# A change to a kernel

A Trainium2 kernel in raw Bass. Each change is traced through the code before it is run; then its result is given, and at the end why.

## The inputs

From the reference program:

~~~python
D_MODEL = 1024
BATCH = 1
SEQ = 512
DEPTH = 2
RET_HEADS = 4
RET_QK_DIM = 128
RET_V_DIM = 256
RET_QK_W = RET_HEADS * RET_QK_DIM
RET_V_W = RET_HEADS * RET_V_DIM
RET_CHUNK = 128
ROPE_BASE = 10000.0
POOL_WINDOWS = (2, 4, 8, 16)
POOL_GROUPS = 4
POOL_GROUP_DIM = D_MODEL // 8
POOL_W = POOL_GROUPS * POOL_GROUP_DIM
N_BRANCH = 2
IN_W = 2 * RET_QK_W + 2 * RET_V_W + POOL_W + N_BRANCH * D_MODEL
IN_SPLITS = (RET_QK_W, 2 * RET_QK_W, 2 * RET_QK_W + RET_V_W, 2 * RET_QK_W + 2 * RET_V_W,
             2 * RET_QK_W + 2 * RET_V_W + POOL_W, 2 * RET_QK_W + 2 * RET_V_W + POOL_W + D_MODEL)
N_EXPERTS = 16
N_GROUPS = 4
EXPERTS_PER_GROUP = N_EXPERTS // N_GROUPS
TOP_K = 2
D_EXPERT = D_MODEL // 2
MOE_BLOCK = 256
EPS = 1e-6
kernel_name = "hybrid_retention_pool_grouped_moe_adaln"
_drawn_inputs = setup_inputs
def setup_inputs(seed: int = 0) -> dict:
    key = jax.random.key(seed)
    ks = jax.random.split(key, 20)
    f32 = jnp.float32
    nrm = lambda k, shape, sc: jax.random.normal(k, shape, f32) * sc
    return {
        "x": nrm(ks[0], (BATCH, SEQ, D_MODEL), 1.0),
        "c": nrm(ks[1], (BATCH, D_MODEL), 1.0),
        "w_ada": nrm(ks[2], (DEPTH, D_MODEL, 6 * D_MODEL), 0.5 * D_MODEL ** -0.5),
        "b_ada": nrm(ks[3], (DEPTH, 6 * D_MODEL), 0.02),
        "norm1_g": 1.0 + nrm(ks[4], (DEPTH, D_MODEL), 0.02),
        "norm2_g": 1.0 + nrm(ks[5], (DEPTH, D_MODEL), 0.02),
        "w_in": nrm(ks[6], (DEPTH, D_MODEL, IN_W), D_MODEL ** -0.5),
        "w_ret_o": nrm(ks[7], (DEPTH, RET_V_W, D_MODEL), RET_V_W ** -0.5),
        "pool_w": nrm(ks[8], (DEPTH, POOL_GROUPS, POOL_GROUP_DIM, POOL_GROUP_DIM), POOL_GROUP_DIM ** -0.5),
        "pool_scale": 1.0 + nrm(ks[9], (DEPTH, POOL_W), 0.1),
        "w_pool_o": nrm(ks[10], (DEPTH, POOL_W, D_MODEL), POOL_W ** -0.5),
        "w_out": nrm(ks[11], (DEPTH, D_MODEL, D_MODEL), D_MODEL ** -0.5),
        "w_router": nrm(ks[12], (D_MODEL, N_EXPERTS), D_MODEL ** -0.5),
        "b_router": nrm(ks[13], (N_EXPERTS,), 0.01),
        "w_e_gate": nrm(ks[14], (DEPTH, N_EXPERTS, D_MODEL, D_EXPERT), D_MODEL ** -0.5),
        "w_e_up": nrm(ks[15], (DEPTH, N_EXPERTS, D_MODEL, D_EXPERT), D_MODEL ** -0.5),
        "w_e_down": nrm(ks[16], (DEPTH, N_EXPERTS, D_EXPERT, D_MODEL), D_EXPERT ** -0.5),
        "final_g": 1.0 + nrm(ks[17], (D_MODEL,), 0.02),
    }
def setup_inputs(seed=0):
    import zlib
    import numpy as np
    out = dict(_drawn_inputs(seed))
    spreads = {}
    factors = {}
    for name, (base, spread) in spreads.items():
        noise = np.random.default_rng([zlib.crc32(name.encode()), seed]).standard_normal(out[name].shape)
        drawn = base * np.exp(spread * noise) if base else spread * noise
        out[name] = __import__('jax').numpy.asarray(drawn.astype(out[name].dtype))
    for name, factor in factors.items():
        out[name] = (out[name] * factor).astype(out[name].dtype)
    return out
~~~

## The kernel

This version passes the check below. Parts that the changes do not touch are left out, as marked.

~~~python
from contextlib import ExitStack
import numpy as np
import concourse.bass as bass
from concourse import mybir
F32 = mybir.dt.float32
F32R = mybir.dt.float32r
I32 = mybir.dt.int32
ALU = mybir.AluOpType
ACT = mybir.ActivationFunctionType
AX = mybir.AxisListType.X
P = 128
D = 1024
T = 512
DEPTH = 2
NT = T // P
# ... lines 16 to 19 left out
NE = 16
NG = 4
EPS = 1e-6
CAP = 128
LEVELS = T // CAP
XG_SLOTS = 4
NOV = 2 * T // CAP - 1
GROUPS = [("q", 4), ("k", 4), ("v0", 4), ("v1", 4), ("u", 4), ("g0", 4), ("g1", 4), ("ap0", 4), ("ar0", 4),
# ... lines 28 to 33 left out
MIX = sum(n for _, n in GROUPS)
EXP = 12
PROD = MIX + EXP * NE
NADA = 12
ADA_PIECES = 4
RAW_SLOTS = 8
W_SLOTS = 4
PRE = 4 * ADA_PIECES
RAW_MIX = MIX + NADA * ADA_PIECES
# ... lines 43 to 91 left out
def constants():
# ... lines 93 to 101 left out
    put("iota", np.tile(i, (P, 1)))
    diag, diag0, off = np.zeros((P, 4, P)), np.zeros((P, 4, 16)), np.zeros((P, 4, 16))
    for g, w in enumerate(WINDOWS):
        a = np.zeros((2 * P, 2 * P))
        for s in range(2 * P):
            lo = max(s + 1 - w, 0)
# ... lines 108 to 130 left out
def build(nc, w, x_in, c_in, consts, rotary, ada_rows, pool_w, pool_scale, final_g, out):
    mod = nc.dram_tensor("mod_rows", (DEPTH * NADA, 512), F32, kind="Internal").ap()
    x_state = nc.dram_tensor("x_state", (P, NT * D), F32, kind="Internal").ap()
    h_rows = nc.dram_tensor("h_rows", (2 * T, D), F32, kind="Internal").ap()
    y_rows = nc.dram_tensor("y_rows", (2 * T, D), F32, kind="Internal").ap()
    h_tiles = h_rows.rearrange("(j t p) d -> t p j d", j=2, t=NT)
    y_tiles = y_rows.rearrange("(j t p) d -> t p j d", j=2, t=NT)
    with ExitStack() as ctx:
        def sem(name):
            return ctx.enter_context(nc.semaphore(name))
# ... lines 141 to 145 left out
        def sb(name, shape, dtype, offset):
            return nc.alloc_sbuf_tensor_at(name, shape, dtype, offset=offset)
# ... lines 148 to 154 left out
        A = region(32)
        q_rot = sb("q_rot", [P, NT, 512], F32, A)
        k_rot = sb("k_rot", [P, NT, 512], F32, A + 8192)
        qT = sb("qT", [P, HEADS, T], F32, A + 16384)
        kT = sb("kT", [P, HEADS, T], F32, A + 24576)
        yT_hi = sb("yT_hi", [P, 8, T], F32R, A)
        yT_lo = sb("yT_lo", [P, 8, T], F32R, A + 16384)
        xgT_hi = sb("xgT_hi", [P, 2, D], F32R, A + 8192)
        xgT_lo = sb("xgT_lo", [P, 2, D], F32R, A + 16384)
        hid = sb("hid", [P, 512], F32, A + 24576)
        hidT_hi = sb("hidT_hi", [P, 512], F32R, A + 26624)
        hidT_lo = sb("hidT_lo", [P, 512], F32R, A + 28672)
        y_pair = sb("y_pair", [P, NT, 2, D], F32, A)
        cond_wide = sb("cond_wide", [P, 8, P], F32, A)
        first_rows = sb("first_rows", [1, 4, 2, 512], F32, A + 4096)
        o_hot = sb("o_hot", [P, 8, P], F32, A)
        o_x = sb("o_x", [P, D], F32, A + 4096)
        o_xT = sb("o_xT", [P, 8, P], F32, A + 8192)
        o_w = sb("o_w", [P, 1024], F32, A + 12288)
        o_sig = sb("o_sig", [P, 2, 256], F32, A + 16384)
        o_hid = sb("o_hid", [P, 512], F32, A + 18432)
        o_hidT = sb("o_hidT", [P, 4, P], F32, A + 20480)
        hot = sb("hot", [P, 2, NT, P], F32R, A + 24576)
        B = region(16)
        y = sb("y", [P, NT, D], F32, B)
        ypT_hi = sb("ypT_hi", [P, 4, T], F32R, B)
        ypT_lo = sb("ypT_lo", [P, 4, T], F32R, B + 8192)
        y_out = sb("y_out", [P, 2, D], F32, B)
        squares = sb("squares", [P, D], F32, B)
        o_y = sb("o_y", [P, D], F32, B + 8192)
        C = region(16)
        x = sb("x", [P, NT, D], F32, C)
# ... lines 187 to 189 left out
        merged = sb("merged", [P, 2, NT, 512], F32, C)
        Dr = region(11)
        scores = sb("scores", [P, 2, T], F32, Dr)
        kv_sum = sb("kv_sum", [P, 3, DV], F32, Dr + 4096)
# ... lines 194 to 199 stand in the diff
        scale_row = sb("scale_row", [P, D], F32, region(4))
        gate_row = sb("gate_row", [P, D], F32, region(4))
        ada_acc = sb("ada_acc", [P, 2, 512], F32, region(4))
        ada_add = sb("ada_add", [P, 2, P], F32, region(1))
# ... lines 204 to 209 left out
        def small(name, n, dtype=F32):
            return sb(name, [P, n], dtype, region(((n * 4 + 63) // 64) * 64 / 1024))
        router_at = B + 8192
        def router_small(name, n, dtype=F32):
            nonlocal router_at
            router_at += (n * 4 + 63) // 64 * 64
            return sb(name, [P, n], dtype, router_at - (n * 4 + 63) // 64 * 64)
        pscale = small("pscale", 4)
        cond = small("cond", 8)
        cond_raw = small("cond_raw", 8)
        ones_r = small("ones_r", P, F32R)
        y_ss = small("y_ss", 16)
        y_std = small("y_std", 16)
        y_rs = small("y_rs", 16)
        x_ss = small("x_ss", 4)
        x_ss0 = small("x_ss0", 4)
        x_ms0 = small("x_ms0", 4)
        x_std = small("x_std", 4)
        x_rs = small("x_rs", 4)
        lg = router_small("lg", 64)
        probs = router_small("probs", 64)
        s4 = router_small("s4", 16)
        s4b = router_small("s4b", 16)
        rt = router_small("rt", 128)
        pairs = router_small("pairs", 96)
        lg_parts = router_small("lg_parts", T)
        r1 = router_small("r1", 4)
        top = router_small("top", 8)
# ... lines 238 to 244 stand in the diff
        slotf = small("slotf", 8)
        posk = router_small("posk", 8)
        hotid = router_small("hotid", 128, F32R)
        ovt = router_small("ovt", 16 * NOV)
        ovt2 = router_small("ovt2", 16 * NOV)
# ... lines 250 to 256 stand in the diff
        o_idx = small("o_idx", 1, I32)
        o_idx_any = small("o_idx_any", 1, I32)
        assert at <= 229344 and router_at <= B + 16384
        def k(name):
            o, n = CONST_AT[name]
            return const[:, o:o + n]
        ps = ctx.enter_context(nc.psum_tensor("ps", [P, 8, 512], F32))
# ... lines 264 to 286 left out
        h_ready = sem("h_ready")
# ... lines 288 to 314 left out
        row_stored = [sem(f"row_stored{i}") for i in range(2)]
        h_half = sem("h_half")
        logits_ready = sem("logits_ready")
        parts_ready = sem("parts_ready")
        parts_copied = sem("parts_copied")
        max_off = sem("max_off")
# ... lines 321 to 326 stand in the diff
        gathered = [sem(f"gathered{i}") for i in range(XG_SLOTS)]
        xgT_ready = sem("xgT_ready")
        xgT_hi_ready = sem("xgT_hi_ready")
        xgT_lo_ready = sem("xgT_lo_ready")
# ... lines 331 to 336 left out
        slots_ready = sem("slots_ready")
# ... lines 338 to 357 left out
        def apart(eng):
            eng.sem_inc(steps, 1)
        @block.sync
        def _(sp):
            def load(piece, s, used):
                sp.wait_ge(raw_used, used)
                if piece in UNUSED:
                    sp.sem_inc(landed[s], 16)
                    return
                sp.dma_start(raw[:, s], w[bass.ds(piece, 1)].rearrange("o p n -> (o p) n")).then_inc(landed[s], 16)
# ... lines 368 to 377 left out
            for t in range(NT):
                sp.dma_start(x[:, t], x_in[:, t * D:(t + 1) * D]).then_inc(x_landed[t], 16)
            for piece in range(PRE, PRE + RAW_SLOTS):
                first_load(piece)
            for l in range(DEPTH):
# ... lines 383 to 387 left out
                for i in (1, 0):
                    if i:
                        sp.wait_ge(w_used, w_done(l, MIX - 1))
# ... lines 391 to 413 left out
        def _(act):
            act.sem_inc(state_ready, 3)
            act.dma_start(cond_raw[:], c_in).then_inc(c_landed, 16)
            act.dma_start(first_rows[:].rearrange("p a b n -> p (a b n)"),
                          ada_rows[0:4].rearrange("a n -> (a n)").unsqueeze(0)).then_inc(first_rows_landed, 16)
# ... lines 419 to 428 left out
            def row_deviations(t):
                act.activation(squares[:], x[:, t], ACT.Square, accum_out=x_ss[:, t:t + 1])
                act.drain()
                act.activation(x_std[:, t:t + 1], x_ss[:, t:t + 1], ACT.Sqrt, bias=k("eps"),
                               scale=1.0 / D).then_inc(x_std_ready, 1)
# ... lines 434 to 438 left out
            def second_half_deviation(t):
                act.activation(squares[:, 512:1024], x[:, t, 512:1024], ACT.Square, accum_out=x_ss[:, t:t + 1])
                act.drain()
                act.activation(x_std[:, t:t + 1], x_ss[:, t:t + 1], ACT.Sqrt, bias=x_ms0[:, t:t + 1],
                               scale=1.0 / D).then_inc(x_std_ready, 1)
            def second_norm_copy(l, t):
                for j in range(2):
                    n = 2 * t + j
                    act.wait_ge(unit_ready, unit_value(l, "h2", n))
# ... lines 448 to 530 left out
            def during(l, name, j):
                if name == "q":
                    copy_rows(l, "q", j)
                elif name in ("v0", "v1"):
                    which, dst = ("q", qT) if name == "v0" else ("k", kT)
                    act.wait_ge(unit_ready, unit_value(l, which, j))
# ... lines 537 to 549 left out
            def expert(l, e):
# ... lines 551 to 554 left out
                def hi_e(n):
# ... lines 556 to 558 left out
                    else:
                        turn = (PRE + RAW_MIX + r) // RAW_SLOTS + (1 if r < RAW_SLOTS else 0)
                        act.wait_ge(landed[r % RAW_SLOTS], l * LANDS + 16 * turn)
                    act.wait_ge(w_used, q0 + (MIX + n + 1))
                    act.activation(w_hi[:, n % W_SLOTS], expert_piece(e, n), ACT.Copy).then_inc(w_hi_ready, 1)
                def sig(half):
                    act.wait_ge(w_used, q0 + (MIX + 4 * half + 4 + W_SLOTS))
# ... lines 566 to 588 left out
            def gathered_hi(E, slot):
                for j in range(2):
                    act.wait_ge(xgT_ready, E * 2 + (j + 1 + 2))
# ... lines 592 to 596 left out
            for t in range(NT):
                act.wait_ge(x_landed[t], 16)
                row_deviations(t)
                if t == 0:
                    act.wait_ge(first_sum, 3)
                    act.activation(shift_row[:, 512:1024], ps[:, 1], ACT.Copy).then_inc(first_copied, 1)
# ... lines 603 to 609 left out
            for l in range(DEPTH):
# ... lines 611 to 640 left out
                for e in range(NE):
                    if e == NE - 1:
                        act.wait_ge(slots_ready, l + 1)
# ... lines 644 to 659 left out
                for p in range(2):
                    act.wait_ge(row_stored[p], l * 160 + 160)
# ... lines 662 to 669 left out
        def _(v):
            v.sem_inc(raw_used, 2 * RAW_SLOTS)
            v.sem_inc(y_copied, 1)
            v.sem_inc(acc_free, 4)
            v.sem_inc(unit_free, 2)
            v.sem_inc(kv_used, 2)
            v.sem_inc(y_read, 2)
            v.sem_inc(gated, 2)
# ... lines 678 to 683 left out
            v.tensor_copy(cond_wide[:], cond[:].unsqueeze(2).broadcast_to([P, 8, P])).then_inc(cond_ready, 1)
            def lo(l, q, r):
                v.wait_ge(w_hi_ready, l * PROD + (q + 1))
                v.tensor_tensor(w_lo[:, q % W_SLOTS], raw[:, r % RAW_SLOTS], w_hi[:, q % W_SLOTS],
                                ALU.subtract).then_inc(raw_used, 1)
            def ada_products(j, slot, acc):
                for i in range(2):
                    piece = raw[:, slot, 512 * i:512 * i + 512]
                    c = cond[:, 2 * j + i:2 * j + i + 1]
                    if j == 0 and i == 0:
                        one = v.tensor_scalar(ada_acc[:, acc], piece, c, None, ALU.mult)
                    else:
                        one = v.scalar_tensor_tensor(ada_acc[:, acc], piece, c, ada_acc[:, acc], ALU.mult, ALU.add)
# ... lines 697 to 700 left out
            def ada_finish(a_all, scale):
                v.wait_ge(ada_sum, a_all + 1)
                v.wait_ge(ada_add_landed, (a_all + 1) * 16)
                one = v.tensor_tensor(ada_row[:], ps[:, 7, 0:P], ada_add[:, 0], ALU.add)
                if scale:
                    v.drain()
                    one = v.scalar_tensor_tensor(ada_row[:], ada_row[:], 1.0, ada_add[:, 1], ALU.add, ALU.mult)
# ... lines 708 to 714 left out
            for half in range(2):
# ... lines 716 to 719 left out
                cols = slice(512 * half, 512 * half + 512)
                v.scalar_tensor_tensor(scale_row[:, cols], ps[:, 2 + half], 1.0, scale_row[:, cols], ALU.add, ALU.mult)
# ... lines 722 to 724 left out
            v.sem_inc(x_final, NT)
            def inverse_deviation(before, t):
                v.wait_ge(x_std_ready, before + (t + 1))
                v.reciprocal(x_rs[:, t:t + 1], x_std[:, t:t + 1])
                v.drain()
# ... lines 730 to 752 stand in the diff
            def unit_lo_half(l, name, n, dst_hi, dst_lo, t, j):
                bank = 4 + (UNIT0[name] + n) % 2
                v.wait_ge(unit_hi, l * NSPLIT + (SPLIT0[name] + n + 1))
                where = (slice(None), slice(4 * j, 4 * j + 4), slice(t * P, (t + 1) * P))
# ... lines 757 to 763 left out
            def read_group(l, g):
                name = NAMES[g]
                for t in range(NT):
                    if name in ("g0", "g1"):
# ... lines 768 to 770 left out
                        v.tensor_tensor(tmp[:, t % 2], tmp[:, t % 2], ps[:, t], ALU.mult).then_inc(acc_free, 1)
                        v.drain()
                        for j in range(2):
                            h = 2 * pair + j
                            yh = y[:, t, h * DV:(h + 1) * DV]
                            one = v.scalar_tensor_tensor(yh, yh, y_rs[:, 4 * h + t:4 * h + t + 1],
                                                         tmp[:, t % 2, j * DV:(j + 1) * DV], ALU.mult, ALU.mult)
                        one.then_inc(gated, 1)
                    elif name in ("P0", "P1"):
# ... lines 780 to 782 left out
                        v.tensor_tensor(m, m, ps[:, t], ALU.mult).then_inc(acc_free, 1)
                    elif name in ("R0", "R1"):
# ... lines 785 to 787 left out
                        v.tensor_tensor(sig_ret[:, t], sig_ret[:, t], ps[:, t], ALU.mult).then_inc(acc_free, 1)
                        v.drain()
                        v.tensor_tensor(m, m, sig_ret[:, t], ALU.add).then_inc(merged_add, 1)
            def read_output(l, half, t):
# ... lines 792 to 796 left out
                cols = slice(512 * half, 512 * half + 512)
                v.tensor_tensor(tmp[:, t % 2], ps[:, t], gate_row[:, cols], ALU.mult).then_inc(acc_free, 1)
                v.drain()
                v.tensor_tensor(x[:, t, cols], x[:, t, cols], tmp[:, t % 2], ALU.add).then_inc(x_added, 1)
            def retention_pair(l, h0):
                def mask(h):
                    v.wait_ge(score_ready, l * HEADS + (h + 1))
                    v.tensor_tensor(scores[:, h % 2].rearrange("p (n c) -> p n c", n=NT),
                                    ps[:, 4 + h % 2].rearrange("p (n c) -> p n c", n=NT),
                                    k("causal").unsqueeze(1).broadcast_to([P, NT, P]), ALU.mult).then_inc(score_masked, 1)
                def kv(h):
                    for n in range(3):
# ... lines 809 to 814 left out
                        else:
                            src = ps[:, 6, DV:2 * DV] if n == 1 else ps[:, 0, 0:DV]
                            v.scalar_tensor_tensor(kv_sum[:, n], kv_sum[:, n - 1], GAMMA_C[h], src, ALU.mult,
                                                   ALU.add).then_inc(kv_used, 1)
                        v.drain()
                def y_tiles(h, part, bank):
                    v.wait_ge(y_ready, l * 8 + (2 * h + part + 1))
                    for n in (2 * part, 2 * part + 1):
                        v.tensor_scalar(y[:, n, h * DV:(h + 1) * DV], ps[:, bank, DV * (n % 2):DV * (n % 2) + DV],
                                        k("xi")[:, h:h + 1], None, ALU.mult).then_inc(y_read, 1)
# ... lines 825 to 836 left out
            def rotary(l, name, t):
# ... lines 838 to 850 left out
                v.tensor_tensor(dst, dst, tmp[:, t % 2], ALU.add).then_inc(rot_done, 1)
# ... lines 852 to 854 left out
            def during(l, name, j):
# ... lines 856 to 868 left out
                elif name == "ar0":
                    for n in PW_UNITS[j]:
                        v.wait_ge(unit_hi, l * NSPLIT + (SPLIT0["pw"] + n + 1))
                        v.scalar_tensor_tensor(ypT_lo[:, n], ps[:, 4 + (UNIT0["pw"] + n) % 2], pscale[:, n:n + 1],
                                               ypT_hi[:, n], ALU.mult, ALU.subtract).then_inc(unit_free, 1)
# ... lines 874 to 903 left out
            def both_chosen(dst, at_expert):
                v.tensor_tensor(rt[:].rearrange("p (j n) -> p j n", j=2), hots[:].rearrange("p (j n) -> p j n", j=2),
                                at_expert.unsqueeze(1).broadcast_to([P, 2, NE * NT]), ALU.mult)
                v.drain()
                v.tensor_reduce(dst[:], rt[:].rearrange("p (s e) -> p s e", e=NE), AX, ALU.add)
                v.drain()
            def route_tokens(l):
# ... lines 911 to 913 left out
                rt3 = rt[:, 0:64].rearrange("p (t e) -> p t e", e=NE)
                rt4 = rt[:, 0:64].rearrange("p (s e) -> p s e", e=4)
# ... lines 916 to 918 left out
                hot1 = hots[:, 0:64].rearrange("p (t e) -> p t e", e=NE)
                hot2 = hots[:, 64:128].rearrange("p (t e) -> p t e", e=NE)
                def wide(a, n=NE):
                    return a.unsqueeze(2).broadcast_to([P, NT, n])
                def first_largest(dst3, src3, biggest, n, rev):
                    tt(dst3, src3, wide(biggest, n), ALU.is_equal)
                    tt(dst3, dst3, rev.unsqueeze(1).broadcast_to([P, NT, n]), ALU.mult)
                    v.tensor_reduce(r1[:], dst3, AX, ALU.max)
                    v.drain()
                    tt(dst3, dst3, wide(r1[:], n), ALU.is_equal)
                v.wait_ge(logits_ready, l + 1)
                tt(lg3, ps[:, 6, 0:64].rearrange("p (t e) -> p t e", e=NE),
                   k("br").unsqueeze(1).broadcast_to([P, NT, NE]), ALU.add)
# ... lines 932 to 935 left out
                v.tensor_tensor(pairs3[:, :, 0:3], pr4[:, :, 0:3], pr4[:, :, 1:4], ALU.add)
                v.tensor_tensor(pairs3[:, :, 3:5], pr4[:, :, 0:2], pr4[:, :, 2:4], ALU.add)
                tt(pairs3[:, :, 5:6], pr4[:, :, 0:1], pr4[:, :, 3:4], ALU.add)
# ... lines 939 to 943 left out
                group = s4b[:].unsqueeze(2).broadcast_to([P, NT * NG, 4])
                tt(rt4, pr4, group, ALU.mult)
# ... lines 946 to 948 left out
                v.scalar_tensor_tensor(rt3, hot1, -4.0, rt3, ALU.mult, ALU.add)
# ... lines 950 to 953 left out
                v.tensor_tensor(chosen[:], hots[:, 0:64], hots[:, 64:128], ALU.add).then_inc(chosen_ready, 1)
                v.tensor_tensor(r1[:], top[:, 0:4], top[:, 4:8], ALU.add)
                v.drain()
                v.reciprocal(r1[:], r1[:])
                v.drain()
                v.tensor_tensor(wts[:, 0:4], top[:, 0:4], r1[:], ALU.mult)
# ... lines 960 to 984 stand in the diff
                v.tensor_copy(ovc[:, 16:32], ovn[:])
                v.drain()
                a, b = ovc, ovd
                for s in (1, 2, 4, 8):
                    tt(b[:, 16:32], a[:, 16:32], a[:, 16 - s:32 - s], ALU.add)
                    a, b = b, a
                tt(ov_range_f[:, 0:1], ov_range_f[:, 0:1], ov_range_f[:, 1:2], ALU.add)
                tt(ovd[:, 16:32], ovc[:, 16:32], ovn[:], ALU.subtract)
# ... lines 993 to 997 left out
                block_id = k("blockid").unsqueeze(2).broadcast_to([P, NOV, NE])
                v.tensor_tensor(t3, ovd[:, 16:32].unsqueeze(1).broadcast_to([P, NOV, NE]), block_id, ALU.is_le)
                tt(t23, ovc[:, 16:32].unsqueeze(1).broadcast_to([P, NOV, NE]), block_id, ALU.is_gt)
                tt(t3, t3, t23, ALU.mult)
                tt(t3, t3, k("eid").unsqueeze(1).broadcast_to([P, NOV, NE]), ALU.mult)
# ... lines 1003 to 1023 stand in the diff
                    cols = slice(512 * j, 512 * j + 512)
                    v.tensor_tensor(xgT_lo[:, slot, cols], ps[:, 4 + j], xgT_hi[:, slot, cols],
                                    ALU.subtract).then_inc(xgT_lo_ready, 1)
            def expert(l, e):
# ... lines 1028 to 1031 left out
                def lo_e(n):
                    v.wait_ge(w_hi_ready, q0 + (MIX + n + 1))
                    v.tensor_tensor(w_lo[:, n % W_SLOTS], expert_piece(e, n), w_hi[:, n % W_SLOTS],
                                    ALU.subtract).then_inc(raw_used, 1)
                def hidden(half):
                    v.wait_ge(act_sig, E * 2 + (half + 1))
                    v.tensor_tensor(hid[:, 256 * half:256 * half + 256], tmp[:, half, 0:256], ps[:, half, 256:512],
                                    ALU.mult).then_inc(hid_ready, 1)
                def hidT(half):
                    v.wait_ge(hidT_hi_ready, E * 2 + (half + 1))
                    cols = slice(256 * half, 256 * half + 256)
                    v.tensor_tensor(hidT_lo[:, cols], ps[:, 6 + half, 0:256], hidT_hi[:, cols],
                                    ALU.subtract).then_inc(hidT_lo_ready, 1)
                def rows_out(before, half):
                    if half == 0:
                        v.wait_ge(w_used, l * PROD + (MIX + EXP * before + EXP + W_SLOTS))
                        v.wait_ge(row_stored[before % 2], l * 160 + (before // 2) * 16 + 32)
                    cols = slice(512 * half, 512 * half + 512)
                    one = v.tensor_tensor(y_out[:, before % 2, cols], ps[:, 2 + half], gate_row[:, cols], ALU.mult)
# ... lines 1051 to 1068 left out
                if not last:
                    lo_e(12)
                    gathered_lo(E + 1, 1 - odd, [0])
                    lo_e(13)
                    gathered_lo(E + 1, 1 - odd, [1])
                    lo_e(14)
                    lo_e(15)
# ... lines 1076 to 1081 stand in the diff
                    v.scalar_tensor_tensor(x[:, t], y_pair[:, t, 0], wts[:, t:t + 1], x[:, t], ALU.mult, ALU.add)
                    v.drain()
                if 1 in parts:
                    v.scalar_tensor_tensor(x[:, t], y_pair[:, t, 1], wts[:, 4 + t:5 + t], x[:, t], ALU.mult,
                                           ALU.add).then_inc(x_final, 1)
            def normed_output(t):
# ... lines 1088 to 1090 left out
                v.scalar_tensor_tensor(x[:, t], x[:, t], x_rs[:, t:t + 1], scale_row[:], ALU.mult,
                                       ALU.mult).then_inc(norm_done, 1)
            for l in range(DEPTH):
                if l == 0:
                    norm_tile(0, 0, "h1", 0)
                    lo(0, 0, RAW_OF_W[0])
                    norm_lo(0, "h1", 0)
                    for q in range(1, W_SLOTS):
                        lo(0, q, RAW_OF_W[q])
# ... lines 1100 to 1115 left out
                for q in range(LAST["O0"] + 1):
# ... lines 1117 to 1123 left out
                                read_output(l, 0, t)
                        misc(l, NAMES[g])
                    lo(l, q + W_SLOTS, RAW_OF_W[q + W_SLOTS])
                for t in range(NT):
# ... lines 1128 to 1135 stand in the diff
                        before, count = overflow_blocks(v, l)
                    expert(l, e)
                with v.If(count > 0):
                    v.wait_ge(w_used, l * PROD + (PROD + W_SLOTS))
                    apart(v)
                    with v.Fori(0, count) as slot:
                        b = slot + before
                        for j in range(2):
                            for t in range(NT):
                                one = v.tensor_scalar(o_hot[:, 4 * j + t], k("iota"), ov_base[:, 0:1],
                                                      slotf[:, 4 * j + t:4 * j + t + 1], ALU.add, ALU.is_equal)
                        v.drain()
                        v.tensor_scalar(ov_base[:], ov_base[:], float(CAP), None, ALU.add).then_inc(ov_step, 1)
                        v.wait_ge(ov_step, b * OV_STEPS + 2)
                        v.tensor_scalar(o_idx_any[:], ps[:, 6, 0:1], -1.0, 0.0, ALU.add, ALU.max)
                        v.tensor_scalar(o_idx[:], ps[:, 6, 0:1], -1.0, None, ALU.add).then_inc(ov_step, 1)
# ... lines 1152 to 1155 left out
                        for half in range(2):
                            v.tensor_tensor(o_sig[:, half], o_sig[:, half], ps[:, half, 0:256], ALU.mult)
                        v.drain()
                        for half in range(2):
                            one = v.tensor_tensor(o_hid[:, 256 * half:256 * half + 256], o_sig[:, half],
                                                  ps[:, half, 256:512], ALU.mult)
# ... lines 1162 to 1165 left out
                        v.tensor_tensor(o_y[:, 0:512], ps[:, 2], gate_row[:, 0:512], ALU.mult)
                        v.tensor_tensor(o_y[:, 512:1024], ps[:, 3], gate_row[:, 512:1024], ALU.mult).then_inc(ov_step, 1)
                        v.drain()
                v.nop()
                if l < DEPTH - 1:
                    for q in range(W_SLOTS):
                        lo(l + 1, q, RAW_OF_W[q])
# ... lines 1173 to 1179 left out
        def _(pe):
            pe.sem_inc(w_used, W_SLOTS)
            pe.sem_inc(xgT_ready, 2)
# ... lines 1183 to 1186 left out
            def product(l, g, j, t):
# ... lines 1188 to 1195 left out
                for i in range(2):
                    cols = slice(t * P, (t + 1) * P)
# ... lines 1198 to 1210 left out
            def group(l, g):
# ... lines 1212 to 1214 left out
                for j in range(n):
                    for t in range(NT):
# ... lines 1217 to 1224 left out
                        if name in ("v0", "v1") and t == 2:
                            which, src = ("q", q_rot) if name == "v0" else ("k", k_rot)
                            pe.wait_ge(rot_done, l * 8 + (4 * (which == "k") + j + 1))
                            transposes(l, which, j, src[:, j])
# ... lines 1229 to 1238 left out
            def group_tile(l, g, t):
                for j in range(GROUPS[g][1]):
                    if g == 0 and t < NT - 1 and j == 2:
                        norm_transposes(l, 0, "h1", t + 1)
                    if g == NGROUP - 1 and t >= 2 and j == 2:
                        norm_transposes(l, 1, "h2", t - 2)
# ... lines 1245 to 1251 left out
            def transposes(l, name, n, src):
                bank = unit(l, name, n)
                for i in range(4):
                    one = pe.transpose(bank[:, i * P:(i + 1) * P], src[:, i * P:(i + 1) * P], ident)
                one.then_inc(unit_ready, 1)
            def norm_transposes(l, which, name, t):
                if which == 0 or t < NT - 1:
                    pe.wait_ge(h_ready, l * 8 + (4 * which + t + 1))
                for j in range(2):
                    if which == 1 and t == NT - 1:
                        if j == 0:
# ... lines 1263 to 1269 stand in the diff
            def router_parts(l, t0, t1):
                at_wr = CONST_AT["wr"][0]
                for i in range(8):
                    if i % 4 == 0:
                        pe.wait_ge(unit_free, unit_value(l, "h2", 2 * (t1 - 1) + i // 4) + 2)
# ... lines 1275 to 1280 left out
            def retention_pair(l, h0):
                def score(h):
                    for n in range(NT):
                        cols = slice(n * P, (n + 1) * P)
                        one = pe.matmul(ps[:, 4 + h % 2, cols], kT[:, h, cols], qT[:, h, cols], start=True, stop=True)
# ... lines 1286 to 1325 left out
            def misc(l, name):
                if name == "u":
# ... lines 1328 to 1330 left out
                    for g in range(4):
# ... lines 1332 to 1337 left out
                                          skip_group_check=True)
                            a, b = 16 if t == 0 else 0, P if t == NT - 1 else P + 16
                            one = pe.matmul(bank[:, t * P + a:t * P + b], src, band[:, a:b], start=False, stop=t == NT - 1,
                                            skip_group_check=True)
# ... lines 1342 to 1349 stand in the diff
                        one = pe.transpose(ps[:, 4 + j, i * P:(i + 1) * P], xg[e % XG_SLOTS][:, c:c + P], ident)
                    one.then_inc(xgT_ready, 1)
            def expert(l, e):
                E = l * NE + e
# ... lines 1354 to 1357 left out
                def halves_ready(n):
                    pe.wait_ge(raw_used, r0 + (PRE + RAW_MIX + n + 1 + RAW_SLOTS))
# ... lines 1360 to 1385 left out
                def hidden_transposes(half):
                    pe.wait_ge(hid_ready, E * 2 + (half + 1))
                    for i in range(2):
                        c = 256 * half + i * P
                        one = pe.transpose(ps[:, 6 + half, i * P:(i + 1) * P], hid[:, c:c + P], ident)
# ... lines 1391 to 1396 stand in the diff
                down(8)
                down(9)
                if not last:
                    gathered_transposes(l, e + 1)
# ... lines 1401 to 1427 left out
            for l in range(DEPTH):
# ... lines 1429 to 1439 left out
                norm_transposes(l, 1, "h2", 2)
                pe.wait_ge(acc_free, acc_value(l, NGROUP - 1, 0))
                keep_busy(3)
                router_parts(l, 0, 3)
                keep_busy(2)
                norm_transposes(l, 1, "h2", 3)
# ... lines 1446 to 1451 left out
                keep_busy(29)
                pe.wait_ge(chosen_ready, l + 1)
                pe.matmul(ps[:, 7, 0:NE * NT], before_r[:], chosen[:], start=True, stop=False)
                for s in range(1, NT):
                    pe.matmul(ps[:, 7, NE * s:NE * NT], ones_r[:], chosen[:, 0:NE * (NT - s)], start=False, stop=s == NT - 1)
# ... lines 1457 to 1473 stand in the diff
                        before, count = overflow_blocks(pe, l)
                    expert(l, e)
                with pe.If(count > 0):
                    pe.wait_ge(y_copied, l * NE + (NE + 1))
# ... lines 1478 to 1508 left out
        def _(pool):
            pool.dma_start(const[:], consts).then_inc(consts_landed, 16)
            def add_load(a_all):
                src = ada_rows[bass.ds(4 + a_all, 1)].rearrange("o (a i n) -> (o i) a n", a=2, i=4)
                pool.dma_start(ada_add[0:P:32], src).then_inc(ada_add_landed, 16)
            def mod_store(a_all, parity):
                pool.wait_ge(ada_row_ready, a_all + 1)
                apart(pool)
                pool.dma_start(mod[bass.ds(a_all, 1)].rearrange("o (i n) -> (o i) n", i=4), ada_row[0:P:32]
                               ).then_inc(mod_stored[parity], 16)
            def broadcast_rows(dst, first, semaphore):
# ... lines 1520 to 1527 stand in the diff
                if e + XG_SLOTS < NE:
                    pool.wait_ge(xgT_ready, E * 2 + 4)
                    gather(l, e + XG_SLOTS)
                pool.wait_ge(y_copied, E + 2)
                pool.indirect_dma_start(y_rows, bass.IndirectOffsetOnAxis(ap=idx[:, e:e + 1], axis=0), y_out[:, e % 2], None,
                                        bounds_check=2 * T - 1, oob_is_err=False).then_inc(row_stored[e % 2], 16)
            pool.wait_ge(ada_add_clear, 1)
            for l in range(DEPTH):
# ... lines 1536 to 1538 left out
                pool.dma_start(pw[:].rearrange("p g d -> p (g d)"), pool_w[bass.ds(l, 1)].rearrange("o p n -> (o p) n")).then_inc(pw_landed, 16)
                pool.dma_start(pscale[:], pool_scale[bass.ds(l, 1)].rearrange("o p n -> (o p) n")).then_inc(pw_landed, 16)
                pool.wait_ge(h_ready, l * 8 + 4)
# ... lines 1542 to 1544 left out
                for a in range(columns(l)):
# ... lines 1546 to 1556 left out
                    if a == 5:
# ... lines 1558 to 1560 left out
                        broadcast_rows(shift_row, l * NADA + 2, norm_rows)
                        broadcast_rows(scale_row, l * NADA + 4, norm_rows)
                for half in range(2):
                    pool.wait_ge(merged_ready, l * 8 + (4 * half + 4))
                    apart(pool)
                    pool.dma_start(x[:, 2 * half:2 * half + 2].rearrange("p t d -> p (t d)"),
                                   x_state[:, half * 2 * D:(half + 1) * 2 * D]).then_inc(x_back[half], 16)
# ... lines 1568 to 1574 stand in the diff
                apart(pool)
                broadcast_rows(gate_row, l * NADA + 6, gate_landed)
                if l < DEPTH - 1:
                    broadcast_rows(shift_row, l * NADA + 8, norm_rows)
                    broadcast_rows(scale_row, l * NADA + 10, norm_rows)
# ... lines 1580 to 1587 stand in the diff
                        pool.wait_ge(slots_ready, l + 1)
                        before, count = overflow_blocks(pool, l)
                    expert(l, e)
                with pool.If(count > 0):
                    for p in range(2):
                        pool.wait_ge(row_stored[p], l * 160 + 160)
                    apart(pool)
                    with pool.Fori(0, count) as slot:
                        b = slot + before
                        e = pool.value_load(ov_expert[0:1, bass.ds(slot, 1)], min_val=0, max_val=NE - 1)
                        pool.wait_ge(ov_step, b * OV_STEPS + 3)
                        apart(pool)
                        pool.indirect_dma_start(o_x[:], None, h_rows, bass.IndirectOffsetOnAxis(ap=o_idx_any[:, 0:1], axis=0)
                                                ).then_inc(ov_x, 16)
                        for n in range(EXP):
                            pool.wait_ge(ov_step, b * OV_STEPS + (5 + n if n < 8 else 17 + n - 8))
                            apart(pool)
                            pool.dma_start(o_w[:], w[bass.ds(l * RAW + e * EXP + (PRE + RAW_MIX + n), 1)].rearrange("o p n -> (o p) n")
# ... lines 1606 to 1608 left out
                        pool.indirect_dma_start(y_rows, bass.IndirectOffsetOnAxis(ap=o_idx[:, 0:1], axis=0), o_y[:], None,
# ... lines 1610 to 1614 left out
            pool.dma_start(scale_row[:], final_g.broadcast_to([P, D])).then_inc(norm_rows, 16)
            for p in range(2):
                pool.wait_ge(mod_stored[p], 16 * STORES[p])
def weight_stream(w_ada, w_in, w_ret_o, w_pool_o, w_out, w_gate, w_up, w_down):
    out = np.empty((PIECES, P, 1024), np.float32)
    def rows(m, j, c):
        return m[256 * j:256 * j + 256, 512 * c:512 * c + 512].reshape(2, P, 512).transpose(1, 0, 2).reshape(P, 1024)
    n = 0
    for c in range(4):
        for j in range(ADA_PIECES):
            out[n] = rows(w_ada[0], j, c)
            n += 1
    group_of = [g for g, m in GROUPS for _ in range(m)]
    for l in range(DEPTH):
        for s in STREAM:
            if s[0] == "ada":
                a, j = s[1:]
                layer, c = (l, 4 + a) if a < 8 else (min(l + 1, DEPTH - 1), a - 8)
                out[n] = rows(w_ada[layer], j, c)
# ... lines 1634 to 1640 left out
        for e in range(NE):
            for half in range(2):
                cols = slice(256 * half, 256 * half + 256)
# ... lines 1644 to 1693 left out
~~~

## The check

Each version is built for the chip and then run in the instruction-level simulator with its race detector on. The run must end, and the outputs must be finite and agree with the reference within bounds. A version can fail by a data race, a semaphore race, a deadlock, NaN or inf, wrong values, a read of memory that it has not written, or a refusal by the build. The simulator fills memory that was never written with NaN and refuses most reads of bytes that still belong to an earlier tile.

## Change 1, to the kernel above

~~~diff
--- before.py
+++ after.py
@@ -194,6 +194,8 @@
         state = sb("state", [P, 3, DV], F32, Dr + 7168)
         y_sq = sb("y_sq", [P, DV], F32, Dr + 10240)
         h_nat = sb("h_nat", [P, 2, D], F32, Dr)
+        h2 = [sb(f"h2_{t}", [P, D], F32, o) for t, o in enumerate((Dr, Dr + 4096, A, A + 4096))]
+        hot0 = sb("hot0", [P, NT, P], F32, A + 28672)
         sig_ret = sb("sig_ret", [P, NT, 512], F32, Dr)
         xg = [sb(f"xg{s}", [P, D], F32, at_s) for s, at_s in enumerate((A, A + 4096, Dr, Dr + 4096))]
         shift_row = sb("shift_row", [P, D], F32, region(4))
@@ -238,7 +240,8 @@
         wts = small("wts", 8)
         hots = router_small("hots", 128)
         chosen = router_small("chosen", 64, F32R)
-        pos = router_small("pos", 64)
+        chosen_f = sb("chosen_f", [P, 64], F32, router_at - 256)
+        pos = router_small("pos", 80)
         ovn = router_small("ovn", 16)
         ovc = router_small("ovc", 32)
         ovd = router_small("ovd", 32)
@@ -250,7 +253,6 @@
         ov_range_f = small("ov_range_f", 2)
         ov_base = small("ov_base", 1)
         idx = small("idx", NE, I32)
-        idx_any = small("idx_any", XG_SLOTS, I32)
         spare = small("spare", 1)
         ov_range = small("ov_range", 2, I32)
         ov_expert = small("ov_expert", NOV, I32)
@@ -321,6 +323,7 @@
         exp_done = sem("exp_done")
         chosen_ready = sem("chosen_ready")
         pos_ready = sem("pos_ready")
+        hot0_ready = sem("hot0_ready")
         hot_ready = sem("hot_ready")
         idx_sum = sem("idx_sum")
         idx_ready = sem("idx_ready")
@@ -730,23 +733,21 @@
             def norm_tile(l, which, name, t):
                 if t == 0 and (l or which):
                     v.wait_ge(norm_rows, l * 64 + 32 * which)
-                if t >= 2:
+                if t >= 2 and which == 0:
                     v.wait_ge(unit_ready, unit_value(l, name, 2 * (t - 2) + 1))
-                    if which == 1:
-                        v.wait_ge(row_stored[t % 2], l * 160 + 16)
+                h = h2[t] if which else h_nat[:, t % 2]
                 inverse_deviation(l * 8 + 4 * which, t)
                 if which == 1 and t == NT - 1:
                     for half in range(2):
                         cols = slice(512 * half, 512 * half + 512)
-                        v.scalar_tensor_tensor(h_nat[:, t % 2, cols], x[:, t, cols], x_rs[:, t:t + 1], scale_row[:, cols],
+                        v.scalar_tensor_tensor(h[:, cols], x[:, t, cols], x_rs[:, t:t + 1], scale_row[:, cols],
                                                ALU.mult, ALU.mult)
                         v.drain()
-                        v.tensor_tensor(h_nat[:, t % 2, cols], h_nat[:, t % 2, cols], shift_row[:, cols],
-                                        ALU.add).then_inc(h_ready if half else h_half, 1)
+                        v.tensor_tensor(h[:, cols], h[:, cols], shift_row[:, cols], ALU.add).then_inc(h_ready if half else h_half, 1)
                     return
-                v.scalar_tensor_tensor(h_nat[:, t % 2], x[:, t], x_rs[:, t:t + 1], scale_row[:], ALU.mult, ALU.mult)
-                v.drain()
-                v.tensor_tensor(h_nat[:, t % 2], h_nat[:, t % 2], shift_row[:], ALU.add).then_inc(h_ready, 1)
+                v.scalar_tensor_tensor(h[:, 0:D], x[:, t], x_rs[:, t:t + 1], scale_row[:], ALU.mult, ALU.mult)
+                v.drain()
+                v.tensor_tensor(h[:, 0:D], h[:, 0:D], shift_row[:], ALU.add).then_inc(h_ready, 1)
             def norm_lo(l, name, t):
                 for j in range(2):
                     unit_lo_half(l, name, 2 * t + j, hT_hi, hT_lo, t, j)
@@ -960,25 +961,31 @@
                 v.tensor_tensor(wts[:, 4:8], top[:, 4:8], r1[:], ALU.mult)
                 v.tensor_tensor(hotid[:].rearrange("p (s e) -> p s e", e=NE), hots[:].rearrange("p (s e) -> p s e", e=NE),
                                 k("slotid").unsqueeze(2).broadcast_to([P, 2 * NT, NE]), ALU.mult)
-                lo(l, MIX, RAW_MIX)
                 v.wait_ge(pos_ready, l + 1)
-                v.tensor_copy(pos[:], ps[:, 7, 0:64])
-                v.drain()
-                both_chosen(posk, pos[:])
+                v.tensor_copy(pos[:], ps[:, 7, 0:80])
+                v.drain()
+                for t in range(NT):
+                    one = v.tensor_scalar(hot0[:, t], k("iota"), pos[:, NE * t:NE * t + 1], chosen_f[:, NE * t:NE * t + 1],
+                                          ALU.is_equal, ALU.mult)
+                one.then_inc(hot0_ready, 1)
+                both_chosen(posk, pos[:, 0:64])
                 for j in range(2):
                     for t in range(NT):
                         one = v.tensor_scalar(hot[:, j, t], k("iota"), posk[:, 4 * j + t:4 * j + t + 1], None, ALU.is_equal)
                 one.then_inc(hot_ready, 1)
+                lo(l, MIX, RAW_MIX)
+                gathered_lo(l * NE, 0, [0])
                 lo(l, MIX + 1, RAW_MIX + 1)
-                v.wait_ge(idx_sum, l + 1)
-                v.tensor_scalar(idx_any[:], ps[:, 6, 64:64 + XG_SLOTS], -1.0, 0.0, ALU.add, ALU.max)
-                v.tensor_scalar(idx[:], ps[:, 6, 64:80], -1.0, None, ALU.add).then_inc(idx_ready, 1)
+                gathered_lo(l * NE, 0, [1])
                 for q in range(2, W_SLOTS):
                     lo(l, MIX + q, RAW_MIX + q)
-                v.tensor_scalar(ovn[:], ps[:, 7, 64:80], float(CAP), None, ALU.is_gt)
+                v.wait_ge(idx_sum, l + 1)
+                v.tensor_scalar(idx[:], ps[:, 6, 496:512], -1.0, None, ALU.add).then_inc(idx_ready, 1)
+            def overflow_tables(l):
+                v.tensor_scalar(ovn[:], pos[:, 64:80], float(CAP), None, ALU.is_gt)
                 v.drain()
                 for level in range(2, LEVELS):
-                    v.scalar_tensor_tensor(ovn[:], ps[:, 7, 64:80], float(level * CAP), ovn[:], ALU.is_gt, ALU.add)
+                    v.scalar_tensor_tensor(ovn[:], pos[:, 64:80], float(level * CAP), ovn[:], ALU.is_gt, ALU.add)
                     v.drain()
                 v.memset(ovc[:, 0:16], 0.0)
                 v.memset(ovd[:, 0:16], 0.0)
@@ -1003,21 +1010,19 @@
                 v.tensor_reduce(ovt2[:, 0:NOV], t3, AX, ALU.add)
                 v.drain()
                 v.tensor_copy(ov_expert[:], ovt2[:, 0:NOV])
-            def overflow_slots(l):
                 rt3 = rt[:, 0:64].rearrange("p (t e) -> p t e", e=NE)
-                pos3 = pos[:].rearrange("p (t e) -> p t e", e=NE)
+                pos3 = pos[:, 0:64].rearrange("p (t e) -> p t e", e=NE)
                 v.tensor_scalar(ovd[:, 16:32], ovd[:, 16:32], float(NE - 1), float(CAP), ALU.add, ALU.mult)
                 v.drain()
                 tt(ovd[:, 16:32], ovd[:, 16:32], k("ecap"), ALU.subtract)
-                v.tensor_scalar(rt[:, 0:64], pos[:], float(CAP), None, ALU.is_ge)
+                v.tensor_scalar(rt[:, 0:64], pos[:, 0:64], float(CAP), None, ALU.is_ge)
                 v.drain()
                 tt(rt3, rt3, ovd[:, 16:32].unsqueeze(1).broadcast_to([P, NT, NE]), ALU.mult)
                 tt(rt3, rt3, k("ecap").unsqueeze(1).broadcast_to([P, NT, NE]), ALU.add)
                 tt(pos3, rt3, pos3, ALU.add)
-                both_chosen(slotf, pos[:])
+                both_chosen(slotf, pos[:, 0:64])
                 v.memset(ov_base[:], float(NE * CAP))
-                v.drain()
-                v.sem_inc(slots_ready, 1)
+                v.drain().then_inc(slots_ready, 1)
             def gathered_lo(E, slot, halves=(0, 1)):
                 for j in halves:
                     v.wait_ge(xgT_hi_ready, E * 2 + (j + 1))
@@ -1076,6 +1081,8 @@
                 if last:
                     rows_out(e, 0)
                     rows_out(e, 1)
+                if e == 2:
+                    overflow_tables(l)
             def combine(l, t, parts=(0, 1)):
                 if 0 in parts:
                     v.wait_ge(pair_in[t], l * 16 + 16)
@@ -1128,8 +1135,6 @@
                     read_output(l, 1, t)
                     norm_tile(l, 1, "h2", t)
                 route_tokens(l)
-                gathered_lo(l * NE, 0)
-                overflow_slots(l)
                 v.wait_ge(gate_landed, l * 32 + 32)
                 for e in range(NE):
                     if e == NE - 1:
@@ -1263,7 +1268,8 @@
                             pe.wait_ge(h_half, l + 1)
                         else:
                             pe.wait_ge(h_ready, l * 8 + (4 + t + 1))
-                    transposes(l, name, 2 * t + j, h_nat[:, t % 2, 512 * j:512 * j + 512])
+                    h = h2[t] if which else h_nat[:, t % 2]
+                    transposes(l, name, 2 * t + j, h[:, 512 * j:512 * j + 512])
             def keep_busy(n):
                 for _ in range(n):
                     pe.matmul(ps[:, 0], ones_r[:], ones_r[:].unsqueeze(1).broadcast_to([P, 4, P]), start=True, stop=True)
@@ -1342,8 +1348,25 @@
                         one.then_inc(unit_ready, 1)
                     units_done(l, "mix")
                     retention_pair(l, 2)
+            def first_rows_selected(l):
+                pe.wait_ge(hot0_ready, l + 1)
+                for j in range(2):
+                    for i in range(4):
+                        c = (4 * j + i) * P
+                        for t in range(NT):
+                            one = pe.matmul(ps[:, 4 + j, i * P:(i + 1) * P], h2[t][:, c:c + P], hot0[:, t], start=t == 0,
+                                            stop=t == NT - 1)
+                    one.then_inc(xgT_ready, 1)
+            def row_ids(l):
+                pe.wait_ge(hot_ready, l + 1)
+                for j in range(2):
+                    for t in range(NT):
+                        one = pe.matmul(ps[:, 6, 496:512], hot[:, j, t], hotid[:, 64 * j + NE * t:64 * j + NE * t + NE],
+                                        start=j == 0 and t == 0, stop=j == 1 and t == NT - 1)
+                one.then_inc(idx_sum, 1)
             def gathered_transposes(l, e):
-                pe.wait_ge(gathered[e % XG_SLOTS], 16 * ((l * NE + e) // XG_SLOTS + 1))
+                turn = l * 3 + e // XG_SLOTS if e % XG_SLOTS == 0 else (l * NE + e) // XG_SLOTS + 1
+                pe.wait_ge(gathered[e % XG_SLOTS], 16 * turn)
                 for j in range(2):
                     for i in range(4):
                         c = (4 * j + i) * P
@@ -1391,6 +1414,8 @@
                     one.then_inc(hidT_ready, 1)
                 for n in range(6):
                     gate_up(n)
+                    if e == 0 and n == 1:
+                        row_ids(l)
                 hidden_transposes(0)
                 gate_up(6)
                 gate_up(7)
@@ -1457,17 +1482,10 @@
                 for s in range(NT):
                     one = pe.matmul(ps[:, 7, 64:80], ones_r[:], chosen[:, NE * s:NE * s + NE], start=s == 0, stop=s == NT - 1)
                 one.then_inc(pos_ready, 1)
-                keep_busy(10)
-                pe.wait_ge(hot_ready, l + 1)
-                for j in range(2):
-                    for t in range(NT):
-                        one = pe.matmul(ps[:, 6, 64:80], hot[:, j, t], hotid[:, 64 * j + NE * t:64 * j + NE * t + NE],
-                                        start=j == 0 and t == 0, stop=j == 1 and t == NT - 1)
-                one.then_inc(idx_sum, 1)
-                keep_busy(28)
+                keep_busy(9)
                 pe.wait_ge(acc_free, acc_value(l, NGROUP - 1, NT - 1))
-                gathered_transposes(l, 0)
-                keep_busy(8)
+                first_rows_selected(l)
+                keep_busy(2)
                 for e in range(NE):
                     if e == NE - 1:
                         pe.wait_ge(slots_ready, l + 1)
@@ -1520,8 +1538,7 @@
                 src = mod[bass.ds(first, 2)].rearrange("a n -> (a n)").unsqueeze(0).broadcast_to([P, D])
                 pool.dma_start(dst[:], src).then_inc(semaphore, 16)
             def gather(l, e):
-                rows = idx_any[:, e:e + 1] if e < XG_SLOTS else idx[:, e:e + 1]
-                pool.indirect_dma_start(xg[e % XG_SLOTS][:], None, h_rows, bass.IndirectOffsetOnAxis(ap=rows, axis=0),
+                pool.indirect_dma_start(xg[e % XG_SLOTS][:], None, h_rows, bass.IndirectOffsetOnAxis(ap=idx[:, e:e + 1], axis=0),
                                         bounds_check=2 * T - 1, oob_is_err=False).then_inc(gathered[e % XG_SLOTS], 16)
             def expert(l, e):
                 E = l * NE + e
@@ -1568,7 +1585,7 @@
                 for t in range(NT):
                     pool.wait_ge(h_ready, l * 8 + (4 + t + 1))
                     apart(pool)
-                    pool.dma_start(h_tiles[t], h_nat[:, t % 2].unsqueeze(1).broadcast_to([P, 2, D])).then_inc(row_stored[t % 2], 16)
+                    pool.dma_start(h_tiles[t], h2[t][:].unsqueeze(1).broadcast_to([P, 2, D])).then_inc(row_stored[t % 2], 16)
                 pool.wait_ge(x_added, l * 8 + 8)
                 for p in range(2):
                     pool.wait_ge(mod_stored[p], l * 96 + 8 * columns(l))
@@ -1580,8 +1597,9 @@
                 for p in range(2):
                     pool.wait_ge(row_stored[p], l * 160 + 32)
                 pool.wait_ge(idx_ready, l + 1)
+                pool.wait_ge(xgT_ready, l * NE * 2 + 4)
                 apart(pool)
-                for e in range(XG_SLOTS):
+                for e in range(1, XG_SLOTS):
                     gather(l, e)
                 for e in range(NE):
                     if e == NE - 1:
~~~

### Trace

1. The hunks, in order.
   - `h2` is four [P, D] tensors at Dr, Dr+4096, A, A+4096. `hot0` is at A+28672.
   - `chosen_f` is an F32 name over `chosen`, and `pos` grows from 64 to 80 columns.
   - `idx_any` goes, and semaphore `hot0_ready` comes.
   - `norm_tile` writes `h2[t]` when `which` is 1 and drops two waits there.
   - `route_tokens` copies 80 columns of bank 7, builds `hot0`, then `hot`, reorders `lo` and `gathered_lo`, and reads row ids from `ps[:, 6, 496:512]`.
   - `overflow_tables` merges the overflow code and runs after expert 2.
   - PE transposes `h2`. `first_rows_selected` fills banks 4 and 5, and `row_ids` moves into expert 0.
   - `gathered_transposes` gets a new `turn`.
   - Pool stores from `h2[t]`, gathers through `idx` only, skips expert 0, and waits on `xgT_ready`.

2. Space. The router area in bytes: 256+256+64+64+512+384+2048+64+64+512+256+320+64+128+128+64+512+448+448 = 6592, below 8192. `router_at - 256`, taken right after `chosen` (64*4 = 256), is the start of `chosen`. The F32 name is exact in address and covers 0/1 values. Its two pointer scalars with `pos` are both F32, which meets the Trainium skill's rule (VectorE page) that two pointer scalars share a dtype.

3. Overlaps in A. `h2[2]` is A..A+4095, `h2[3]` is A+4096..8191, `xgT_hi` starts at A+8192, `xgT_lo` ends at A+24576, `hot` is A+24576..28671, and `hot0` is A+28672..30719. None of these meet. `yT_hi` shares A, but tile 2 is normalised after `read_output(l, 1, 2)`, so the R products on PE have ended. The buffer holding the transposed merged operand of the O products is in left-out lines. No printed line puts it in A.

4. Do the removed waits leave a store or transpose exposed? Tiles 2 and 3 no longer reuse the buffers of 0 and 1, so `unit_ready` for t-2 is not needed. `row_stored[0]` now can have stores 0 and 2 in flight together. Its waits ask for l*160+32 or more, which needs both in full. The old wait at layer 1 (176) also implied that the scatters of layer 0 had ended. ACT waits for l*160+160 on both before the layer closes, and the `pair_in` loads feed VectorE through ACT. That closes the idx write of layer 1 too.

5. `hot0` values. `pos` column 16t is the rank for expert 0 of the token in tile t. `is_equal` with iota, times chosen, gives one 1 per occupied slot and zero columns for empty ones. The matmul has stationary `h2[t][:, c:c+P]` (tokens by dims) and moving `hot0[:, t]` (tokens by slots), so the output is dims by slots, as the transposes gave. Ranks of 128 and above match no iota value. Each 128-column group runs t=0..3 before the next `start`, so clearing bits in the bank, per the Trainium skill's PSUM page, harms no open sum.

6. Banks 4 and 5 before `first_rows_selected`. Router parts already waited for `unit_free` of unit 7. `xgT_ready` rises once per j: layer 0 goes 2 to 4, layer 1 goes 34 to 36. Pool waits for l*32+4, i.e. 4 and 36, and then may overwrite `h2[3]`, `h2[0]` and `h2[1]` as xg1, xg2 and xg3. The h stores are covered by the two waits at l*160+32. Gather 4 overwrites A (xg0) behind the same waits.

7. `gathered[0]`. Layer 0 gathers experts 4, 8 and 12 into it: 16, 32, 48. `turn` for e=4 is 1, for e=12 is 3, for layer 1 e=4 is 3+1=4, and for e=12 is 6. Slots 1 to 3 keep four per layer: e=1 gives 1, layer 1 e=1 gives 17//4+1=5. All agree.

8. Can the moved `row_ids` deadlock? VectorE waits for `idx_sum` after lo MIX..MIX+3 and both `gathered_lo` halves. PE reaches `row_ids` after gate_up(0) and gate_up(1), which need two of those lo pieces and the first xgT half. `hot_ready` is already raised. Pool's wait for `idx_ready` follows the `gate_row` broadcast, and expert 1's rows are asked for by PE only after down(9). No cycle appears. ACT's order between `gathered_hi` and w_hi copies is left out, but neither depends on a later VectorE step in this chain.

9. Is `hot` overwritten by `hid` before `row_ids` reads it? `hidden(0)` waits `act_sig`, which waits for w_used of pieces 0..3. Those finish on PE after `row_ids`, since matmuls complete in program order. `hidT_lo` over `hot0` comes later still.

10. Bank 6 has PE transposes at columns 0..255 against VectorE's read of 496..511. `hidden_transposes(0)` waits `hid_ready`, which VectorE raises after the idx instruction. Bank 7 has the copy to `pos` before any hid step, and the overflow code now reads `pos[:, 64:80]`. No late PSUM read is left.

11. `overflow_tables` at e == 2 reads `hots`, `pos`, `rt`. Experts write `y_out` (B..B+8191), `hid`, `tmp`; the router area starts at B+8192, and `o_y` comes only in the overflow loop. `tt` served the sibling function already, so it is visible. `drain().then_inc` raises `slots_ready` once per layer, and consumers wait only at expert 15.

12. Clamp removed. With about 64 tokens per expert, many slots hold -1, and the gather skips those rows. Who wrote xg1, xg2 and xg3 there? Norm 2 wrote `h2_3`, `h2_0` and `h2_1` over all 128 partitions, and `h2_2` lies under xg0. The stale rows are finite, each becomes its own column of xgT, and the scatter skips it again with -1. By bytes, every read is of written memory. A check that goes by the tensor's name could object here, and earlier at `chosen_f`; these are fixed-address allocations, with no tile release between them in the printed lines.

13. The riskiest new access is the read of unfilled xg1..xg3 rows, covered by the full writes of `h2` in the same bytes. Next is the gather overwriting `h2[3]`, closed by `pool.wait_ge(xgT_ready, l * NE * 2 + 4)`. Values, counts and orders all close, so the forecast is a pass, with doubt left for name-based ownership and the unseen buffer of step 3.

Verdict before the run: it passes the check (chance of passing: 72 in 100).

### Result

The version read memory that it had not written, or went out of bounds.

~~~text
RuntimeError: Attempt to read data for sbuf tensor chosen_f_138 (id: 95) accessed memory that's potentially conflicting with
  - chosen_137 (line 147, 
~~~

## Trying a fix

Step 12 touched this fault: it named a possible objection by name at `chosen_f`, but set it aside. The message, cut after `(line 147, `, refuses `chosen_f_138` over `chosen_137`, the only name written. The same slip may await skipped -1 rows of xg1..xg3 and xg0. `chosen_f` needs its own write.

~~~diff
--- before.py
+++ after.py
@@ -241,5 +241,5 @@
         hots = router_small("hots", 128)
         chosen = router_small("chosen", 64, F32R)
-        chosen_f = sb("chosen_f", [P, 64], F32, router_at - 256)
+        chosen_f = router_small("chosen_f", 64)
         pos = router_small("pos", 80)
         ovn = router_small("ovn", 16)
@@ -254,4 +254,5 @@
         ov_base = small("ov_base", 1)
         idx = small("idx", NE, I32)
+        idx_any = small("idx_any", XG_SLOTS, I32)
         spare = small("spare", 1)
         ov_range = small("ov_range", 2, I32)
@@ -954,4 +955,5 @@
                 first_largest(hot2, rt3, top[:, 4:8], NE, k("rev16"))
                 v.tensor_tensor(chosen[:], hots[:, 0:64], hots[:, 64:128], ALU.add).then_inc(chosen_ready, 1)
+                v.tensor_tensor(chosen_f[:], hots[:, 0:64], hots[:, 64:128], ALU.add)
                 v.tensor_tensor(r1[:], top[:, 0:4], top[:, 4:8], ALU.add)
                 v.drain()
@@ -981,4 +983,5 @@
                     lo(l, MIX + q, RAW_MIX + q)
                 v.wait_ge(idx_sum, l + 1)
+                v.tensor_scalar(idx_any[:], ps[:, 6, 497:497 + XG_SLOTS], -1.0, 0.0, ALU.add, ALU.max)
                 v.tensor_scalar(idx[:], ps[:, 6, 496:512], -1.0, None, ALU.add).then_inc(idx_ready, 1)
             def overflow_tables(l):
@@ -1539,5 +1542,6 @@
                 pool.dma_start(dst[:], src).then_inc(semaphore, 16)
             def gather(l, e):
-                pool.indirect_dma_start(xg[e % XG_SLOTS][:], None, h_rows, bass.IndirectOffsetOnAxis(ap=idx[:, e:e + 1], axis=0),
+                rows = idx_any[:, e - 1:e] if e <= XG_SLOTS else idx[:, e:e + 1]
+                pool.indirect_dma_start(xg[e % XG_SLOTS][:], None, h_rows, bass.IndirectOffsetOnAxis(ap=rows, axis=0),
                                         bounds_check=2 * T - 1, oob_is_err=False).then_inc(gathered[e % XG_SLOTS], 16)
             def expert(l, e):
~~~

`chosen_f` is now written by its own add, with drains before `hot0` reads it, and the router area rises from 6592 to 6848 bytes, below 8192. Clamped ids for experts 1 to 4 fill every row of all four xg tensors in each layer; the scatters still skip -1. `idx_any` takes back its former 64 bytes. No semaphore count moves. The remaining risk is an overlap or order in left-out lines, which the early stop hid. Chance of passing: 77 in 100.

The patched version passed the check.

The run confirms that the refusal at `chosen_f` is gone; the patched version was not run on a chip. There the patch only quiets the check: the same sums are read from a second copy. That the same slip awaits the xg rows is not shown by either run. The gathers write under the xg names, but without the clamp they skip the rows whose id is -1, and the first run stopped before any such row was read. The clamp was not tested alone, and it gives up part of the change, the removal of `idx_any`. Step 12 did not predict the refusal outright either: it named the objection under a condition and then set it aside.

## Why change 1 failed

The check refuses most reads of bytes that still belong to an earlier tile. As the message applies it here, bytes last written through one name belong to that name, and a read under another name is refused although the address and the values agree. In the failing version the last printed write of these 256 bytes before the read goes through `chosen`. Other names, such as `y` and `ypT_lo`, also lie over them and are used earlier in the layer, but before the change the chosen sum was never read under a second name: `both_chosen` worked from `hots`, and PE read `chosen` under its own name.

The added sum alters no value. By the Trainium skill's SBUF page an operand is a start address with steps and counts. The failing version would read the same 0 and 1 words, with drains after their write, so the printed code shows no harm on a chip from this alias (not run).

The trace in hindsight. Step 2 went wrong. It closed the alias with "The F32 name is exact in address and covers 0/1 values", which settles the bytes but never asks who wrote `chosen_f` under that name. The printed code has no such write before the `hot0` loop.

Step 12 reached the place, "and earlier at `chosen_f`", then excused it because the allocations have fixed addresses and no tile release. That was an assumption about the checker, and step 13 kept it only as doubt. Step 12 also put the xg rows in the same class, and the try followed it. The runs leave that open: a gather writes under the xg name but skips the -1 rows, whereas `chosen_f` had no writer at all. The pass of the patched version does not show that the clamp was needed.

The recounted space total, 6592, and the `turn` values of step 7 hold.

To carry over. When a change adds a second fixed-address name over a live buffer, find for every byte read under the new name a write under that same name, later than the last write through another name; without it this simulator refuses most reads, and matching address, size and values do not satisfy it there.
